# A change to a kernel

A Trainium2 kernel in Tile. Each change is traced through the code before it is run; then its result is given, and at the end why.

## The inputs

From the reference program:

~~~python
D_MODEL = 1024
BATCH = 1
SEQ = 256
DEPTH = 1
GLA_HEADS = 4
GLA_DK = 64
GLA_DV = 128
GLA_LOWRANK = 16
GLA_TAU = 16.0
GLA_CHUNK = 64
MOBA_HEADS = 8
MOBA_DH = 64
MOBA_BLOCK = 256
MOBA_TOPK = 3
MOBA_QCHUNK = 128
REL_BUCKETS = 32
REL_MAX_DIST = 128
MEM_LEN = 256
MEM_HEADS = 4
MEM_DH = 128
N_GROUPS = 4
EXPERTS_PER_GROUP = 8
N_EXPERTS = N_GROUPS * EXPERTS_PER_GROUP
TOPK_IN_GROUP = 2
D_EXPERT = 512
MOE_BLOCK = 128
EPS = 1e-6
GLA_QK = GLA_HEADS * GLA_DK
GLA_V = GLA_HEADS * GLA_DV
MOBA_W = MOBA_HEADS * MOBA_DH
MEM_W = MEM_HEADS * MEM_DH
IN_SPLITS = (GLA_QK, GLA_QK, GLA_V, GLA_V, GLA_LOWRANK, MOBA_W, MOBA_W, MOBA_W, D_MODEL, D_MODEL)
D_IN = sum(IN_SPLITS)
SPLIT_POINTS = tuple(sum(IN_SPLITS[:i + 1]) for i in range(len(IN_SPLITS) - 1))
DEPTH_2 = 2
DIFF_HEADS = 4
DIFF_HEAD_DIM = 64
DIFF_WIDTH = DIFF_HEADS * 2 * DIFF_HEAD_DIM
SB_HEADS = 8
SB_HEAD_DIM = 64
SB_WIDTH = SB_HEADS * SB_HEAD_DIM
IN_COLS = 3 * DIFF_WIDTH + 3 * SB_WIDTH + 2 * D_MODEL
def setup_inputs(seed=0):
    out = dict(first_inputs(seed))
    for name, value in second_inputs(seed + 1).items():
        if name != "x":
            out[name + "_2"] = value
    return out
def setup_inputs(seed=0):
    import zlib
    import numpy as np
    out = dict(_drawn_inputs(seed))
    spreads = {}
    factors = {'g_mem': 4.167,
     'g_cross': 3.888,
     'b_gate_2': 8.0,
     'diff_subln_2': 4.814,
     'norm_ffn_2': 3.074,
     'norm_final_2': 8.043,
     'g_moe': 3.242,
     'b_router_group': 8.0,
     'b_router_expert': 3.523}
    for name, (base, spread) in spreads.items():
        noise = np.random.default_rng([zlib.crc32(name.encode()), seed]).standard_normal(out[name].shape)
        drawn = base * np.exp(spread * noise) if base else spread * noise
        out[name] = __import__('jax').numpy.asarray(drawn.astype(out[name].dtype))
    for name, factor in factors.items():
        out[name] = (out[name] * factor).astype(out[name].dtype)
    return out
~~~

## The kernel

This version passes the check below. Parts that the changes do not touch are left out, as marked.

~~~python
import collections
import functools
import itertools
import math
from contextlib import ExitStack
import numpy as np
import concourse.bass as bass
import concourse.tile as tile
from concourse import mybir
from concourse._compat import with_exitstack
F32 = mybir.dt.float32
F32R = mybir.dt.float32r
I32 = mybir.dt.int32
AF = mybir.ActivationFunctionType
ALU = mybir.AluOpType
AX = mybir.AxisListType
P = 128
T = 256
NT = T // P
D = 1024
KD = D // P
KC = 2
RAW = 4
MOE_RAW = 15
LAG = 3
PAST = 12
E0_DOWN = 44
E0_FIRST = 3
OVER = 11
NATIVE = (3, 8, 13)
NATIVE_FROM = 3
NATIVE_TO = 13
NATIVE_END = ()
EPS = 1e-6
NEG = -1e30
BUCKET_FROM = [16, 19, 21, 24, 27, 31, 35, 40, 46, 52, 59, 67, 77, 87, 99, 113]
def _bucket(d):
    return d if d < 16 else 16 + sum(d >= b for b in BUCKET_FROM) - 1
def make_consts():
    i = np.arange(P)
    s, c = i[:, None], i[None, :]
    f = np.float32
    cols = {}
    cols["ident"] = (s == c).astype(f)
    cols["tri16"] = ((s <= c) & (s // 64 == c // 64)).astype(f) / f(16.0)
    cols["nlincl"] = -(s >= c).astype(f)
    cols["nones"] = -np.ones((P, P), f)
    cols["ones"] = np.ones((P, P), f)
    cols["before"] = (s < c).astype(f)
    cols["kltq"] = (s < c).astype(f)
    cneg = np.where(c <= s, 0.0, NEG).astype(f)
    cols["cneg"] = np.concatenate([np.zeros((P, P), f), cneg, cneg], 1)
    e, r = np.arange(64)[None, :] // 32, np.arange(64)[None, :] % 32
    cols["comb"] = ((s // 64 == e) & (s % 32 == r)).astype(f)
    cols["slots"] = np.broadcast_to(np.arange(32, dtype=f) - f(1000), (P, 32))
    cols["index"] = i.astype(f)[:, None]
    cols["down_from"] = np.broadcast_to(64 - np.arange(32, dtype=f), (P, 32))
    cols["order"] = np.broadcast_to(np.arange(32, dtype=f), (P, 32))
    oh = np.zeros((P, 384), f)
    for j in range(384):
        if j <= 255:
            oh[_bucket(255 - j), j] = 1.0
        else:
            oh[32, j] = NEG
    cols["bucket"] = oh
    inv = (10000.0 ** (-np.arange(0, 64, 2) / 64.0)).astype(f)
    ang = (np.arange(T, dtype=f)[:, None] * inv[None, :]).astype(f)
    cs, sn = np.cos(ang).astype(f), np.sin(ang).astype(f)
    cc = np.concatenate([cs, cs], 1)
    ss = np.concatenate([-sn, sn], 1)
    cols["cos"] = cc.reshape(NT, P, 64).transpose(1, 0, 2).reshape(P, NT * 64)
    cols["sin"] = ss.reshape(NT, P, 64).transpose(1, 0, 2).reshape(P, NT * 64)
    where, at = {}, 0
    for k in sum(GROUPS, ()):
        where[k] = (at, cols[k].shape[1])
        at += cols[k].shape[1]
    table = np.ascontiguousarray(np.concatenate([cols[k] for k in where], 1).astype(f))
    return table, where
GROUPS = (("ident", "ones", "before", "comb", "slots", "index", "down_from", "order"), ("tri16", "bucket"),
          ("cos", "sin", "cneg", "kltq", "nlincl", "nones"))
CONSTS, WHERE = make_consts()
@with_exitstack
def forward(ctx: ExitStack, tc: tile.TileContext, a: dict, out: bass.AP, dbg=None, upto=99):
    nc = tc.nc
    mm = nc.tensor.matmul
    const = ctx.enter_context(tc.tile_pool(name="const", bufs=1))
    big = ctx.enter_context(tc.tile_pool(name="big", bufs=1))
    wraw = ctx.enter_context(tc.tile_pool(name="wraw", bufs=RAW))
    whi = ctx.enter_context(tc.tile_pool(name="whi", bufs=4))
    wlo = ctx.enter_context(tc.tile_pool(name="wlo", bufs=4))
    tmp = ctx.enter_context(tc.tile_pool(name="tmp", bufs=2))
    gbp = ctx.enter_context(tc.tile_pool(name="gbp", bufs=1))
    sml = ctx.enter_context(tc.tile_pool(name="sml", bufs=3))
    psm = ctx.enter_context(tc.tile_pool(name="psm", bufs=4, space=bass.MemoryType.PSUM))
    pst = ctx.enter_context(tc.tile_pool(name="pst", bufs=2, space=bass.MemoryType.PSUM))
    psa = ctx.enter_context(tc.tile_pool(name="psa", bufs=2, space=bass.MemoryType.PSUM))
    dram = ctx.enter_context(tc.tile_pool(name="dram", bufs=1, space=bass.MemoryType.DRAM))
    def new(pool, shape, dt=F32, name="t", **kw):
        return pool.tile(shape, dt, name=name, tag=name, **kw)
    def bcast_rows(ap, n=P):
        return bass.AP(tensor=ap.tensor, offset=ap.offset, ap=[[0, n]] + [list(x) for x in ap.ap])
    x = new(big, [P, NT, D], name="x")
    ctab = {}
    def constants(pool, names, eng):
        first, end = WHERE[names[0]][0], sum(WHERE[names[-1]])
        v = new(pool, [P, end - first], name="c_" + names[0])
        eng.dma_start(out=v, in_=a["consts"][:, first:end])
        for k in names:
            ctab[k] = v[:, WHERE[k][0] - first:sum(WHERE[k]) - first]
    constants(const, GROUPS[0][:1], nc.scalar)
    for t in range(NT):
        nc.sync.dma_start(out=x[:, t], in_=a["x"][0, t * P:(t + 1) * P, :])
    cst = ctab.get
    ident = cst("ident")
    mhalf = new(const, [P, 8], name="mhalf")
    nc.vector.memset(mhalf, -0.5)
    def rstd_of(ss, n, dim, name):
        v = new(sml, [P, 8], name="v_" + name)
        nc.vector.tensor_scalar(v[:, :n], ss, 1.0 / dim, EPS, op0=ALU.mult, op1=ALU.add)
        r = new(sml, [P, 8], name="r_" + name)
        nc.gpsimd.tensor_tensor(r[:, :n], v[:, :n], mhalf[:, :n], op=ALU.pow)
        return r
    def gain(ap, pool=gbp, eng=nc.sync):
        g = new(pool, [P, D], name="gain")
        eng.dma_start(out=g, in_=bcast_rows(ap))
        return g
    def split(pool, shape, name):
        return new(pool, shape, F32R, name=name + "h"), new(pool, shape, F32R, name=name + "l")
    def free(ins):
        return ins
    def transpose_split(src, hi, lo, t, nk, scale=None, order=free):
        ps = new(pst, [P, 4, P], name="tp")
        for k in range(nk):
            order(nc.tensor.transpose(ps[:, k, :], src[:, k * P:(k + 1) * P], ident))
        h, l = hi[:, :, t * P:(t + 1) * P], lo[:, :, t * P:(t + 1) * P]
        if scale is None:
            order(nc.scalar.activation(h, ps[:, :nk], AF.Copy))
            order(nc.vector.tensor_sub(l, ps[:, :nk], h.bitcast(F32)))
        else:
            nc.scalar.activation(h, ps[:, :nk], AF.Copy, scale=scale)
            nc.vector.scalar_tensor_tensor(l, ps[:, :nk], scale, h.bitcast(F32), op0=ALU.mult, op1=ALU.subtract)
    def new_h(pool=big, pre="h"):
        return [split(pool, [P, 4, T], pre + n) for n in "AB"]
    def slices(*halves):
        return [(h[0][:, k], h[1][:, k]) for h in halves for k in range(h[0].shape[1])]
    class Norm:
        def __init__(self, g, pool=big, pre="h"):
            self.g, self.h = g, new_h(pool, pre)
            self.ss = new(sml, [P, 2, NT], name="ss" + pre)
        def feed(self, src, t, half, order=free):
            hs = slice(half * 512, half * 512 + 512)
            xg = new(tmp, [P, 512], name="xg")
            order(nc.vector.tensor_mul(xg, src, self.g[:, hs]))
            transpose_split(xg, *self.h[half], t, 4, order=order)
            sq = new(tmp, [P, 512], name="sq", bufs=1)
            order(nc.scalar.activation(sq, src, AF.Square, accum_out=self.ss[:, half, t:t + 1]))
        def done(self):
            s2 = new(sml, [P, NT], name="s2")
            nc.vector.tensor_add(s2, self.ss[:, 0], self.ss[:, 1])
            self.r = rstd_of(s2, NT, D, "n")
            self.xs = slices(*self.h)
            return self
        def scale(self, t):
            return self.r[:, t:t + 1]
    def norm_rows(src, g, out):
        ss = new(sml, [P, 1], name="ss")
        nc.scalar.activation(out, src, AF.Square, accum_out=ss)
        r = rstd_of(ss, 1, D, "n")
        nc.vector.scalar_tensor_tensor(out, src, r[:, 0:1], g, op0=ALU.mult, op1=ALU.mult)
    def scaled(dst, src, r, eng):
        if eng == "s":
            nc.scalar.activation(dst, src, AF.Copy, scale=r)
        else:
            nc.vector.tensor_scalar(dst, src, r, None, op0=ALU.mult)
    def keep(ins):
        return tc.keep_in_program_order(ins)
    def chunk(pool, tag, kc, n, dt=F32):
        v = new(pool, [P, KC, 512], dt, name=tag, **({"bufs": 2} if tag == "Y" else {}))
        return v if n == 512 else v.rearrange("p k n -> p (k n)")[:, 0:kc * n].rearrange("p (k n) -> p k n", n=n)
    def load(parts, kc, n, pool=wraw, tag="raw"):
        raw = chunk(pool, tag, kc, n)
        at = 0
        for src in parts:
            w = src.shape[1]
            nc.sync.dma_start(out=raw[:, :kc, at:at + w], in_=src.rearrange("(k p) n -> p k n", p=P))
            at += w
        return raw
    def high(raw, kc, n, order=free):
        h = chunk(whi, "wh", kc, n, F32R)
        order(nc.scalar.activation(h[:, :kc], raw[:, :kc], AF.Copy))
        return h
    def low(raw, h, kc, n, order=free):
        l = chunk(wlo, "wl", kc, n, F32R)
        order(nc.vector.tensor_sub(l[:, :kc], raw[:, :kc], h[:, :kc].bitcast(F32)))
        return l
    def halves(raw, kc, n, *order):
        h = high(raw, kc, n, *order)
        return h, low(raw, h, kc, n, *order)
    def wload(parts, kc, n):
        return halves(load(parts, kc, n), kc, n)
    def dense(xs, parts, n, evac, tail=1):
        nk = len(xs)
        ps = [new(psm, [P, 512], name="mm") for _ in range(NT)]
        step = KC if n == 512 else nk
        chunks = [(k0, min(step, nk - k0)) for k0 in range(0, nk, step)]
        def go(t, k0, kc, wh, wl):
            for i, (part, ww) in enumerate(((0, wh), (1, wh), (0, wl))):
                for k in range(kc):
                    mm(ps[t][:, :n], xs[k0 + k][part][:, t * P:(t + 1) * P], ww[:, k, :n],
                       start=(k0 == 0 and i == 0 and k == 0), stop=(k0 + kc == nk and i == 2 and k == kc - 1))
        held = []
# ... lines 212 to 222 left out
    def add_to_x(xs, W, then=None):
        for half in range(2):
            hs = slice(half * 512, (half + 1) * 512)
            def evac(t, ps):
                nc.vector.tensor_add(x[:, t, hs], x[:, t, hs], ps)
                if then:
                    then(x[:, t, hs], t, half)
            dense(xs, [W[:, hs]], 512, evac, tail=3 if half else 1)
    def dump(name, ap):
        if dbg is not None and name in dbg:
            nc.sync.dma_start(out=dbg[name], in_=ap)
    gmix = gain(a["g_mix"][0], eng=nc.gpsimd)
    nc.scalar.preload_act_table_set("natural_log_exp_and_others")
    n1 = Norm(gmix)
    for t in range(NT):
        for half in range(2):
# ... lines 239 to 242 left out
    mp = mix.enter_context(tc.tile_pool(name="mixp", bufs=1))
# ... lines 244 to 283 left out
    def evac(t, pp):
        qk = new(tmp, [P, 512], name="rows")
        scaled(qk, pp, n1.scale(t), "s")
        ps = new(pst, [P, 4, P], name="tp")
        for k in range(4):
            nc.tensor.transpose(ps[:, k, :], qk[:, k * P:(k + 1) * P], ident)
        ts = slice(t * P, (t + 1) * P)
        nc.vector.scalar_tensor_tensor(qe[:, :, ts], ps[:, 0:2], 0.125, qe[:, :, ts], op0=ALU.mult, op1=ALU.mult)
        nc.vector.tensor_mul(ke[:, :, ts], ke[:, :, ts], ps[:, 2:4])
        nc.vector.scalar_tensor_tensor(qi[:, :, ts], ps[:, 0:2], 0.125, qi[:, :, ts], op0=ALU.mult, op1=ALU.mult)
        nc.vector.tensor_mul(kd[:, :, ts], kd[:, :, ts], ps[:, 2:4])
# ... lines 295 to 304 left out
    bdram = dram.tile([8, 384], F32, name="bdram")
    nc.gpsimd.dma_start(out=bdram, in_=brow)
    rdram = dram.tile([P, 8 * 384], F32, name="rdram")
# ... lines 308 to 333 left out
    def rows_into(dst, nrm):
        return lambda t, ps: scaled(dst[:, t], ps, nrm.scale(t), "sv"[t])
# ... lines 336 to 356 left out
    def rows_T(dst, nrm, scale=1.0):
        def evac(t, pp):
            qm = new(tmp, [P, 512], name="rows")
            scaled(qm, pp, nrm.scale(t), "vs"[t])
            ps = new(pst, [P, 4, P], name="tp")
            for k in range(4):
                nc.tensor.transpose(ps[:, k, :], qm[:, k * P:(k + 1) * P], ident)
            nc.scalar.activation(dst[:, :, t * P:(t + 1) * P], ps, AF.Copy, scale=scale)
        return evac
# ... lines 366 to 388 left out
    for t in range(NT):
        nc.sync.dma_start(out=mem[:, t], in_=a["mem"][0, t * P:(t + 1) * P, :])
    nmem = Norm(gain(a["g_mem"]), mp, "m")
    for half in range(2):
        for t in range(NT):
            nmem.feed(mem[:, t, half * 512:half * 512 + 512], t, half)
    nmem.done()
    def softmax_scores(h, ps, qT, kT, rows, j):
        mm(ps[:, 0:256], qT[rows, j, P:2 * P], kT[rows, j, 0:256], start=True, stop=True)
        mm(ps[:, 256:384], qT[rows, j, 0:P], kT[rows, j, 0:P], start=True, stop=True)
# ... lines 399 to 409 left out
    def transpose_probs(p, pool):
        ps = new(pst, [P, 512], name="tp")
        for b in range(3):
            nc.tensor.transpose(ps[:, b * P:(b + 1) * P], p[:, b * P:(b + 1) * P], ident)
        pT = new(pool, [P, 3, P], name="pT", bufs=2)
        nc.any.tensor_copy(pT, ps[:, 0:384].rearrange("p (b q) -> p b q", b=3))
        return pT
# ... lines 417 to 426 left out
    for t in range(NT):
# ... lines 428 to 430 left out
        transpose_split(om, *omT, t, 4)
    kTc = new(big, [P, 4, T], name="kTc")
    vc = new(big, [P, NT, 512], name="vc")
    w_ckv = a["w_ckv"][0]
    dense(nmem.xs, [w_ckv[:, 0:512]], 512, rows_T(kTc, nmem))
    dense(nmem.xs, [w_ckv[:, 512:1024]], 512, rows_into(vc, nmem))
    rg = new(mp, [P, NT, 512], name="rg")
    dense(n1.xs, [w_in[:, 1024:1536]], 512, rows_into(rg, n1))
    zg = new(mp, [P, 2, NT, D], name="zg")
    def gates(nrm, zg, W, base, bias=None):
        for i in range(4):
            def evac(t, ps):
                dst = zg[:, i // 2, t, (i % 2) * 512:(i % 2) * 512 + 512]
                if bias is None:
                    scaled(dst, ps, nrm.scale(t), "s")
                else:
                    nc.vector.scalar_tensor_tensor(dst, ps, nrm.scale(t), bias[:, i * 512:(i + 1) * 512], op0=ALU.mult, op1=ALU.add)
            dense(nrm.xs, [W[:, base + 512 * i:base + 512 * (i + 1)]], 512, evac)
    def gate_tanh(zg):
        for i in range(2):
            nc.scalar.activation(zg[:, i], zg[:, i], AF.Tanh, scale=0.5)
    def merge(pool, zg, o1, o2, names, W1, W2, Wout, then):
        for half in range(2):
            hs = slice(half * 512, (half + 1) * 512)
            def evac(t, ps):
                nc.vector.scalar_tensor_tensor(zg[:, 0, t, hs], zg[:, 0, t, hs], 1.0, ps, op0=ALU.add, op1=ALU.mult)
            dense(slices(o1), [W1[:, hs]], 512, evac)
        halves = []
        for half in range(2):
# ... lines 460 to 462 left out
            def evac(t, ps):
                nc.vector.scalar_tensor_tensor(zg[:, 1, t, hs], zg[:, 1, t, hs], 1.0, ps, op0=ALU.add, op1=ALU.mult)
                nc.vector.tensor_add(zg[:, 0, t, hs], zg[:, 0, t, hs], zg[:, 1, t, hs])
                transpose_split(zg[:, 0, t, hs], *m, t, 4, scale=0.5)
            dense(slices(o2), [W2[:, hs]], 512, evac, tail=2 if half else 1)
        add_to_x(slices(*halves), Wout, then)
    gates(n1, zg, w_in, 3088)
    ogT = split(mp, [P, 4, T], "mA")
    for t in range(NT):
        th = new(mp, [P, 512], name="th", bufs=2)
        nc.scalar.activation(th, rg[:, t], AF.Tanh, scale=0.5)
        nc.vector.scalar_tensor_tensor(th, th, 1.0, rg[:, t], op0=ALU.add, op1=ALU.mult)
        nc.vector.tensor_mul(th, th, gglab)
        nc.vector.tensor_mul(og[:, t], og[:, t], th)
        transpose_split(og[:, t], *ogT, t, 4, scale=0.5)
    gate_tanh(zg)
    n2 = Norm(gain(a["g_cross"][0]))
    merge(mp, zg, ogT, omT, ("mA", "mB"), a["w_proj_gla"][0], a["w_proj_moba"][0], a["w_out"][0], n2.feed)
    n2.done()
    mix.close()
    rawstack = ExitStack()
    rowp = rawstack.enter_context(tc.tile_pool(name="rowp", bufs=1, reuse_waits="tile"))
    moeraw = rawstack.enter_context(tc.tile_pool(name="moeraw", bufs=MOE_RAW, reuse_waits="tile"))
    def finish():
        for t in range(NT):
            nc.sync.dma_start(out=out[0, t * P:(t + 1) * P, :], in_=x[:, t])
    if upto <= 1:
        return finish()
    with tc.tile_pool(name="crossp", bufs=1, reuse_waits="tile") as cp:
        qTc = new(cp, [P, 4, T], name="qTc")
        dense(n2.xs, [a["w_cq"][0]], 512, rows_T(qTc, n2, 128.0 ** -0.5), tail=2)
        oT = split(cp, [P, 4, T], "ocT")
        pm = []
        for h in range(4):
            ps = new(psm, [P, NT, T], name="mm")
            for t in range(NT):
                mm(ps[:, t], qTc[:, h, t * P:(t + 1) * P], kTc[:, h], start=True, stop=True)
            nm = new(sml, [P, NT], name="nm")
            nc.vector.tensor_reduce(nm, ps, axis=AX.X, op=ALU.max, negate=True)
            p = new(cp, [P, NT, T], name="pc", bufs=4)
            sm = new(sml, [P, NT], name="sm")
            for t in range(NT):
                nc.scalar.activation(p[:, t], ps[:, t], AF.Exp, bias=nm[:, t:t + 1], accum_out=sm[:, t:t + 1])
            rc = new(sml, [P, NT], name="rc")
            nc.vector.reciprocal(rc, sm)
            for t in range(NT):
                nc.vector.tensor_scalar(p[:, t], p[:, t], rc[:, t:t + 1], None, op0=ALU.mult)
            pm.append(p)
        for h in range(4):
            p = pm[h]
            pt = new(pst, [P, NT, T], name="tp")
            for b in range(2):
                for t in range(NT):
                    nc.tensor.transpose(pt[:, b, t * P:(t + 1) * P], p[:, t, b * P:(b + 1) * P], ident)
            pT = new(cp, [P, NT, T], name="pTc", bufs=2)
            nc.any.tensor_copy(pT, pt)
            po = new(psa, [P, 512], name="at")
            for b in range(2):
                mm(po[:, 0:T], vc[:, b, h * P:(h + 1) * P], pT[:, b], start=(b == 0), stop=(b == 1))
            nc.scalar.activation(oT[0][:, h], po[:, 0:T], AF.Copy)
            nc.vector.tensor_sub(oT[1][:, h], po[:, 0:T], oT[0][:, h].bitcast(F32))
        gmoe = gain(a["g_moe"][0])
        xgm = new(cp, [P, NT, D], name="xgm")
        ssm = new(sml, [P, 2, NT], name="ssm")
        hTf = [new(big, [P, 4, T], F32R, name=n).bitcast(F32) for n in ("hAh", "hBh")]
        pl = []
        def logits(t, half):
            for k in range(4 * half, 4 * half + 4):
                keep(mm(pl[t][:, 0:36], hTf[half][:, k % 4, t * P:(t + 1) * P], wr[:, k], start=(k == 0), stop=(k == KD - 1)))
        def feed_moe(src, t, half):
            hs = slice(half * 512, half * 512 + 512)
            if half and t == 0:
                pl.extend(new(psm, [P, 512], name="mm") for _ in range(NT))
                for i in range(NT):
                    logits(i, 0)
            nc.vector.tensor_mul(xgm[:, t, hs], src, gmoe[:, hs])
            ps = new(pst, [P, 4, P], name="tp")
            for k in range(4):
                keep(nc.tensor.transpose(ps[:, k, :], xgm[:, t, half * 512 + k * P:half * 512 + (k + 1) * P], ident))
            sq = new(tmp, [P, 512], name="sq", bufs=1)
            nc.scalar.activation(sq, src, AF.Square, accum_out=ssm[:, half, t:t + 1])
            nc.scalar.copy(hTf[half][:, :, t * P:(t + 1) * P], ps)
            if half and t:
                logits(0, 1)
        xr = new(rowp, [P, NT, D], name="xr")
        wr = new(rowp, [P, KD, 36], name="wr")
        nc.gpsimd.dma_start(out=wr[:, :, 0:4], in_=a["w_router_group"][0].rearrange("(k p) n -> p k n", p=P))
        nc.gpsimd.dma_start(out=wr[:, :, 4:36], in_=a["w_router_expert"][0].rearrange("(k p) n -> p k n", p=P))
        rb = new(rowp, [P, 36], name="rb")
        nc.gpsimd.dma_start(out=rb[:, 0:4], in_=bcast_rows(a["b_router_group"][0]))
        nc.gpsimd.dma_start(out=rb[:, 4:36], in_=bcast_rows(a["b_router_expert"][0]))
        add_to_x(slices(oT), a["w_co"][0], feed_moe)
        ss = new(sml, [P, NT], name="s2")
        nc.vector.tensor_add(ss, ssm[:, 0], ssm[:, 1])
        rm = rstd_of(ss, NT, D, "m")
        logits(1, 1)
        lg = new(rowp, [P, NT, 36], name="lg")
        for t in range(NT):
            nc.vector.scalar_tensor_tensor(lg[:, t], pl[t][:, 0:36], rm[:, t:t + 1], rb, op0=ALU.mult, op1=ALU.add)
        for t in range(NT):
            keep(nc.scalar.activation(xr[:, t], xgm[:, t], AF.Copy, scale=rm[:, t:t + 1]))
    if upto <= 2:
        return finish()
    moe = ExitStack()
    mp = moe.enter_context(tc.tile_pool(name="moep", bufs=1, reuse_waits="tile"))
    mp2 = moe.enter_context(tc.tile_pool(name="moep2", bufs=1, reuse_waits="tile"))
    shared = [(big, "hAl"), (big, "hAh"), (big, "hBh")] + [(wraw, "raw")] * RAW
    free = [(moeraw, "raw")] * MOE_RAW + [(big, n) for n in ("kTc", "vc", "hBl")] + [(gbp, "gain")]
    raws = itertools.chain(shared[3:] + free + shared[:1], [(mp, "Y")] * 2, shared[3:] + free + shared[:1], itertools.cycle(shared[3:] + free + shared[:3]))
    closing = []
    def nextraw():
        return next(v for v in raws if not closing or v[0] not in (big, gbp) or v[1] in ("kTc", "vc"))
    wg, wu, wd = a["w_exp_gate"][0], a["w_exp_up"][0], a["w_exp_down"][0]
    def product(lhs, W, nk):
        acc = [new(psa, [P, 512], name="at") for _ in range(NT)]
        for k0 in range(0, nk, KC):
            raw = load([W[k0 * P:(k0 + KC) * P, :]], KC, 512, *nextraw())
            for t in range(NT):
                for k in range(KC):
                    keep(mm(acc[t], lhs(k0 + k, t), raw[:, k], start=(k0 + k == 0), stop=(k0 + k == nk - 1)))
                yield
        return acc
    e0 = []
    def expert0():
        def rows(k, t):
            return hTf[k // 4][:, k % 4, t * P:(t + 1) * P]
        acc = yield from product(rows, wg[0], KD)
        yield
        h0 = new(mp, [P, NT, 512], name="Y", bufs=2)
        for t in range(NT):
            keep(nc.scalar.activation(h0[:, t], acc[t], AF.Sigmoid, scale=rm[:, t:t + 1]))
            keep(nc.vector.scalar_tensor_tensor(h0[:, t], acc[t], rm[:, t:t + 1], h0[:, t], op0=ALU.mult, op1=ALU.mult))
        acc = yield from product(rows, wu[0], KD)
        yield
        for t in range(NT):
            keep(nc.vector.scalar_tensor_tensor(h0[:, t], acc[t], rm[:, t:t + 1], h0[:, t], op0=ALU.mult, op1=ALU.mult))
        yield
        hT0 = new(mp, [P, 4, T], name="Y", bufs=2)
        for t in range(NT):
            ps = new(pst, [P, 4, P], name="tp")
            for k in range(4):
                keep(nc.tensor.transpose(ps[:, k, :], h0[:, t, k * P:(k + 1) * P], ident))
            keep(nc.scalar.copy(hT0[:, :, t * P:(t + 1) * P], ps))
        e0.append(hT0)
    def expert0_down():
        hT0 = e0[0]
        for half in range(2):
            hs = slice(half * 512, (half + 1) * 512)
            acc = yield from product(lambda k, t: hT0[:, k, t * P:(t + 1) * P], wd[0, :, hs], 4)
            for t in range(NT):
                keep(nc.vector.scalar_tensor_tensor(x[:, t, hs], acc[t], wt[:, t, 0:1], x[:, t, hs], op0=ALU.mult, op1=ALU.add))
    side = expert0()
    for _ in range(E0_FIRST):
        next(side)
    def s3(name, n):
        return new(mp, [P, NT, n], name=name)
    def b3(v, n):
        return v.to_broadcast([P, NT, n])
    counting = new(rowp, [P, 2, P], F32R, name="counting")
    before, ones = counting[:, 0], counting[:, 1]
    nc.gpsimd.tensor_copy(before, cst("before"))
    nc.gpsimd.tensor_copy(ones, cst("ones"))
    def each(v):
        return v.rearrange("p t (g o) -> p t g o", o=1).to_broadcast([P, NT, 4, 8])
    def by_group(v):
        return v.rearrange("p t (g e) -> p t g e", g=4)
    tt, stt = nc.vector.tensor_tensor, nc.vector.scalar_tensor_tensor
    order, down_from = cst("order"), cst("down_from")
    def first_max(v, n, name, op=ALU.is_equal):
        m, at, mi, oh = s3("m" + name, 1), s3("at" + name, n), s3("mi" + name, 1), s3("oh" + name, n)
        nc.vector.tensor_reduce(m, v, axis=AX.X, op=ALU.max)
        for t in range(NT):
            stt(at[:, t], v[:, t], m[:, t], down_from[:, 0:n], op0=ALU.is_equal, op1=ALU.mult)
        nc.vector.tensor_reduce(mi, at, axis=AX.X, op=ALU.max)
        keep(tt(oh, at, b3(mi, n), op=op))
        return m, oh
    gm, others = first_max(lg[:, :, 0:4], 4, "g", ALU.not_equal)
    em = s3("em", 32)
    stt(by_group(em), each(others), NEG, by_group(lg[:, :, 4:36]), op0=ALU.mult, op1=ALU.add)
    m1, oh1 = first_max(em, 32, "a")
    em2 = s3("em2", 32)
    stt(em2, oh1, -3e38, em, op0=ALU.mult, op1=ALU.add)
    m2, oh2 = first_max(em2, 32, "b")
    am = new(mp, [P, NT, 32], F32R, name="am")
    keep(tt(am, oh1, oh2, op=ALU.add))
    pk = new(psm, [P, NT, 32], name="mm")
    keep(mm(pk[:, 0], before, am[:, 0], start=True, stop=True))
    keep(mm(pk[:, 1], before, am[:, 1], start=True, stop=False))
    keep(mm(pk[:, 1], ones, am[:, 0], start=False, stop=True))
    key = s3("key", 32)
    keep(stt(key, am.bitcast(F32), -1000.0, pk, op0=ALU.mult, op1=ALU.add))
    xs2 = [new(mp, [P, KD, 3, 2, 32], F32R, name="xs%d" % i) for i in range(2)]
    hs2 = []
    for v in xs2:
        nc.gpsimd.memset(v[:, :, 1].bitcast(F32), 0.0)
    comb = cst("comb")
    slots = cst("slots")
    sels, Yg, sT = {}, {}, {}
    UNITS = [(1 + 2 * u, 2 + 2 * u) for u in range(7)] + [(15,)] + [(2 * u, 2 * u + 1) for u in range(8, 16)]
    last = len(UNITS) - 1
    agenda, clock = collections.defaultdict(list), [0]
    def at(n, fn, *args):
        if n <= 0:
            fn(*args)
        else:
            agenda[clock[0] + n].append((fn, args))
    def tick():
        clock[0] += 1
        for fn, args in agenda.pop(clock[0], ()):
            fn(*args)
    def flush():
        while agenda:
            tick()
    def select(u):
        n = sum(len(v) for v in UNITS[u:u + 2])
        e0 = UNITS[u][0]
        sel = sels[u] = new(mp2, [P, NT, 4, 32], name="sel")
        if n < 4:
            nc.gpsimd.memset(sel[:, :, n:], 0.0)
        keep(tt(sel[:, :, 0:n], key[:, :, e0:e0 + n].rearrange("p t (e o) -> p t e o", o=1).to_broadcast([P, NT, n, 32]),
                slots[:, None, None, :].to_broadcast([P, NT, n, 32]), op=ALU.is_equal))
    def take(u, k0):
        ps = new(pst, [P, 4, 2, 2, 32], name="tp")
        for k in range(4):
            for t in range(NT):
                keep(mm(ps[:, k].rearrange("p u e r -> p (u e r)"), xr[:, t, (k0 + k) * P:(k0 + k + 1) * P],
                        sels[u][:, t].rearrange("p e r -> p (e r)"), start=(t == 0), stop=(t == NT - 1)))
        return ps
    def put(k0, ps, units=(0, 1)):
        views = [(xs2[i][:, k0:k0 + 4, 0::2], ps[:, :, i]) for i in units]
        for v, src in views:
            keep(nc.scalar.copy(v[:, :, :, 0], src))
        for v, src in views:
            keep(tt(v[:, :, :, 1], src, v[:, :, :, 0].bitcast(F32), op=ALU.subtract))
    def gather(u, first, step, lag):
        select(u)
        for i in range(2):
            at(first + step * i, lambda k0: at(lag, put, k0, take(u, k0)), 4 * i)
# ... lines 701 to 723 left out
    wodram = dram.tile([16, T], F32, name="wodram")
    iddram = dram.tile([17], I32, name="iddram")
    def past_slots():
# ... lines 727 to 754 left out
        nc.gpsimd.dma_start(out=iddram.rearrange("(o n) -> o n", o=1), in_=ids)
    def parts(xf, e, nk, last, acc, W, col):
        def go(k0, *ww):
            for w in ww:
                for k in range(KC):
                    lhs = xf[:, k0 + k, e * 64:e * 64 + P]
                    keep(mm(acc, lhs.bitcast(F32) if len(ww) == 1 else lhs, w[:, k],
                            start=(e == 0 and k0 == 0 and w is ww[0] and k == 0),
                            stop=(e == last and k0 + KC == nk and w is ww[-1] and k == KC - 1)))
        return [(W[k0 * P:(k0 + KC) * P, col:col + 512], functools.partial(go, k0)) for k0 in range(0, nk, KC)]
    ahead, ready = collections.deque(), collections.deque()
    def stream(chunks, unit, native=NATIVE):
        for i, (src, go) in enumerate(chunks):
            if ready:
                go(*ready.popleft())
            else:
                raw = ahead.popleft() if ahead else load([src], KC, 512, *nextraw())
                go(*([raw] if i in native and NATIVE_FROM <= unit <= NATIVE_TO else halves(raw, KC, 512, keep)))
            tick()
    def flat(v):
        return v.rearrange("p k a b c -> p k (a b c)")
# ... lines 776 to 787 left out
        def turn():
            for t in range(NT):
                nc.tensor.transpose(ps[:, t * P:(t + 1) * P], selw[:, t].rearrange("p e d r -> p (e d r)"), ident)
            at(LAG, read)
        def read():
            sT[u] = new(mp, [P, T], name="selT", bufs=4)
            keep(nc.scalar.copy(sT[u], ps[:, 0:T]))
        at(2, turn)
    def up_chunks(u, G=None, U=None):
        return [c for e, x_ in enumerate(UNITS[u]) for acc, W in ((G, wg), (U, wu))
                for c in parts(flat(xs2[u % 2]), e, KD, len(UNITS[u]) - 1, acc, W[x_], 0)]
    def up(u):
        G, U = new(psm, [P, 512], name="mm"), new(psm, [P, 512], name="mm")
        at(2 if u else PAST, weights, u)
        stream(up_chunks(u, G, U), u)
        gu = [new(tmp, [P, 512], name="rows") for _ in range(2)]
        ps = new(psm, [P, 2, 4, 64], name="mm")
        def read(i, v):
            keep(nc.scalar.copy(gu[i], v))
            for k in range(4):
                keep(mm(ps[:, i, k], gu[i][:, k * P:(k + 1) * P], comb, start=True, stop=True))
        def hidden():
            if u < 2:
                hs2.append(new(mp, [P, 4, 3, 2, 32], F32R, name="hs%d" % u))
                nc.gpsimd.memset(hs2[u][:, :, 1].bitcast(F32), 0.0)
            hs = hs2[u % 2]
            hid = new(mp2, [P, 4, 64], name="hid")
            keep(nc.scalar.activation(hid, ps[:, 0], AF.Sigmoid))
            keep(nc.vector.tensor_mul(hid, hid, ps[:, 0]))
            keep(nc.vector.tensor_mul(hid, hid, ps[:, 1]))
            hv = hid.rearrange("p k (e r) -> p k e r", e=2)
            keep(nc.scalar.copy(hs[:, :, 0::2, 0], hv))
            keep(tt(hs[:, :, 0::2, 1], hv, hs[:, :, 0::2, 0].bitcast(F32), op=ALU.subtract))
        at(LAG - 4, read, 0, G)
        at(LAG, read, 1, U)
        at(LAG + 2, hidden)
    def down_chunks(u, Y=(None, None)):
        return [c for e, x_ in enumerate(UNITS[u]) for half in range(2)
                for c in parts(flat(hs2[u % 2]), e, 4, len(UNITS[u]) - 1, Y[half], wd[x_], half * 512)]
    def down(u):
        Y = [new(psa, [P, 512], name="at") for _ in range(2)]
        stream(down_chunks(u, Y), u)
        Yg[u] = new(mp, [P, 2, 512], name="Y", bufs=2)
        for half in range(2):
            at(LAG - 2 + 2 * half, lambda *v: keep(nc.scalar.copy(*v)), Yg[u][:, half], Y[half])
    def scatter(units, first, step, lag):
        def piece(t, half):
            hs = slice(half * 512, (half + 1) * 512)
            ps = new(pst, [P, 512], name="tp")
            for i, u in enumerate(units):
                mm(ps, sT[u][:, t * P:(t + 1) * P], Yg[u][:, half], start=(i == 0), stop=(i == len(units) - 1))
            at(lag, read, t, half, hs, ps)
        def read(t, half, hs, ps):
            keep(nc.vector.tensor_add(x[:, t, hs], x[:, t, hs], ps))
        for half in range(2):
            for t in range(NT):
                at(first + step * (2 * half + t), piece, t, half)
    def to_all(v):
        ps = new(pst, [P, 512], name="tp")
        keep(mm(ps, cst("ones")[0:1], v[0:1], start=True, stop=True))
        at(LAG, lambda: keep(nc.scalar.copy(v, ps)))
    def overflow():
        n = nc.values_load(ids[0:1, 16:17], min_val=0, max_val=15)
        hTo = [new(big, [P, 4, T], F32R, name=v).bitcast(F32) for v in ("hAh", "hBh")]
        hh = new(big, [P, 4, T], F32R, name="hAl").bitcast(F32)
        with tc.For_i(0, n, 1) as i:
            idt = new(mp, [1, 1], I32, name="idt")
            nc.sync.dma_start(out=idt, in_=iddram[bass.ds(i, 1)].rearrange("(o n) -> o n", o=1))
            for t in range(NT):
                for half in range(2):
                    hs = slice(half * 512, half * 512 + 512)
                    ps = new(pst, [P, 4, P], name="tp")
                    for k in range(4):
                        nc.tensor.transpose(ps[:, k, :], xr[:, t, half * 512 + k * P:half * 512 + (k + 1) * P], ident)
                    nc.scalar.copy(hTo[half][:, :, t * P:(t + 1) * P], ps)
            wot = new(mp, [P, NT], name="wot")
            nc.sync.dma_start(out=wot, in_=wodram[bass.ds(i, 1)].rearrange("o (t p) -> p (o t)", p=P))
            e = nc.values_load(idt[0:1, 0:1], min_val=0, max_val=31)
            for j in range(4):
                js = slice(j * P, (j + 1) * P)
                pg_, pu_ = new(psa, [P, 512], name="at"), new(psa, [P, 512], name="at")
                for ps, W in ((pg_, wg), (pu_, wu)):
                    ww = new(wraw, [P, KD, P], name="raw")
                    nc.sync.dma_start(out=ww, in_=W[bass.ds(e, 1), :, js].rearrange("o (k p) n -> p (o k) n", p=P))
                    for k in range(KD):
                        mm(ps[:, 0:T], ww[:, k], hTo[k // 4][:, k % 4], start=(k == 0), stop=(k == KD - 1))
                sg = new(tmp, [P, 512], name="rows")
                nc.scalar.activation(sg[:, 0:T], pg_[:, 0:T], AF.Sigmoid)
                nc.vector.tensor_mul(sg[:, 0:T], sg[:, 0:T], pg_[:, 0:T])
                nc.vector.tensor_mul(hh[:, j], sg[:, 0:T], pu_[:, 0:T])
            for half in range(2):
                hsl = slice(half * 512, (half + 1) * 512)
                py = [new(psa, [P, 512], name="at") for _ in range(NT)]
                for k0 in range(0, 4, KC):
                    ww = new(wraw, [P, KC, 512], name="raw")
                    nc.sync.dma_start(out=ww, in_=wd[bass.ds(e, 1), k0 * P:(k0 + KC) * P, hsl].rearrange("o (k p) n -> p (o k) n", p=P))
                    for t in range(NT):
                        for k in range(KC):
                            mm(py[t], hh[:, k0 + k, t * P:(t + 1) * P], ww[:, k], start=(k0 + k == 0), stop=(k0 + k == 3))
                for t in range(NT):
                    stt(x[:, t, hsl], py[t], wot[:, t:t + 1], x[:, t, hsl], op0=ALU.mult, op1=ALU.add)
    def spread(side, step=1):
        if next(side, at) is not at:
            at(step, spread, side, step)
    first = [load([src], KC, 512, *nextraw()) for src, _ in up_chunks(0)[:4]]
    firsth = [high(v, KC, 512, keep) for v in first]
    select(0)
    taken = [take(0, k0) for k0 in (0, 4)]
    for i in range(2):
        ready.append((firsth[i], low(first[i], firsth[i], KC, 512, keep)))
    for i in range(2):
        put(4 * i, taken[i], (0,))
    for i in range(2, 4):
        ready.append((firsth[i], low(first[i], firsth[i], KC, 512, keep)))
    for i in range(2):
        at(2, put, 4 * i, taken[i], (1,))
    at(LAG + 1, spread, shares())
    spread(side, 2)
    at(PAST, spread, past_slots(), LAG)
    at(E0_DOWN, spread, expert0_down())
    for u in range(last + 1):
        if u == last:
            closing.append(True)
            gf, g12 = new(gbp, [P, D], name="gain"), new(mp, [P, D], name="xs0")
            nc.gpsimd.dma_start(out=gf[0:1], in_=bcast_rows(a["g_final"], 1))
            nc.gpsimd.dma_start(out=g12[0:1], in_=bcast_rows(a["norm_attn_2"][0], 1))
            nc.gpsimd.tensor_tensor(g12[0:1], g12[0:1], gf[0:1], op=ALU.mult)
            for i, (v, half) in enumerate(itertools.product((gf, g12), range(2))):
                at(4 + 2 * i, to_all, v[:, half * 512:half * 512 + 512])
        up(u)
        if u == OVER:
            for (src, _), v in zip(down_chunks(u - 1) + up_chunks(u + 1), itertools.takewhile(lambda v: v not in shared, raws)):
                ahead.append(load([src], KC, 512, *v))
            overflow()
        if u % 2 and u < last:
            gather(u + 1, 1, 2, 3)
        if u:
            down(u - 1)
            if u % 2 == 0:
                scatter([u - 2, u - 1], LAG + 2, 3, 2)
    sums = [[new(psm, [P, 512], name="mm") for _ in range(NT)] for _ in range(2)]
    Y = [new(psa, [P, 512], name="at") for _ in range(2)]
    Yg[last] = new(mp, [P, 2, 512], name="Y", bufs=2)
    n3 = Norm(g12)
    ss2 = new(sml, [P, 2, NT], name="ss2")
    def hs(half):
        return slice(half * 512, half * 512 + 512)
    def add(t, half, u):
        lhs, rhs = (ident, x[:, t, hs(half)]) if u is None else (sT[u][:, t * P:(t + 1) * P], Yg[u][:, half])
        keep(mm(sums[half][t], lhs, rhs, start=(u is None), stop=(u == last)))
    def rows_out(half):
        keep(nc.scalar.copy(Yg[last][:, half], Y[half]))
    both = [(t, half) for half in range(2) for t in range(NT)]
    for i, v in enumerate(both):
        at(1 + i, add, *v, None)
        at(5 + i, add, *v, last - 1)
    at(5, rows_out, 0)
    chunks = down_chunks(last, Y)
    stream([chunks[i] for i in (0, 1, 4, 5, 2, 3, 6, 7)], NATIVE_TO, NATIVE_END)
    rows_out(1)
    flush()
    xg, tp = {}, {}
    def feed(v):
        t, half = v
        xg[v] = new(tmp, [P, 512], name="xg")
        keep(nc.vector.tensor_mul(xg[v], sums[half][t], g12[:, hs(half)]))
    def turn(v):
        tp[v] = new(pst, [P, 4, P], name="tp")
        for k in range(4):
            keep(nc.tensor.transpose(tp[v][:, k, :], xg[v][:, k * P:(k + 1) * P], ident))
    def place(v, part):
        t, half = v
        h, l = (w[:, :, t * P:(t + 1) * P] for w in n3.h[half])
        if part == 0:
            keep(nc.scalar.activation(h, tp[v], AF.Copy))
        else:
            keep(nc.vector.tensor_sub(l, tp[v], h.bitcast(F32)))
    def store(v):
        t, half = v
        keep(nc.scalar.copy(x[:, t, hs(half)], sums[half][t]))
    a0, a1, b0, b1 = both
    for v in (a0, a1):
        add(*v, last)
        store(v)
        feed(v)
    turn(a0)
    add(*b0, last)
    place(a0, 0)
    place(a0, 1)
    turn(a1)
    add(*b1, last)
    store(b0)
    feed(b0)
    place(a1, 0)
    place(a1, 1)
    turn(b0)
    store(b1)
    feed(b1)
    place(b0, 0)
    place(b0, 1)
    turn(b1)
    place(b1, 0)
    place(b1, 1)
    for t, half in both:
        sq = new(tmp, [P, 512], name="sq", bufs=1)
        nc.scalar.activation(sq, x[:, t, hs(half)], AF.Square, accum_out=n3.ss[:, half, t:t + 1])
    n3.done()
    for t, half in both:
        v = x[:, t, hs(half)]
        nc.vector.tensor_mul(v, v, gf[:, hs(half)])
        sq = new(tmp, [P, 512], name="sq", bufs=1)
        nc.scalar.activation(sq, v, AF.Square, accum_out=ss2[:, half, t:t + 1])
    s2 = new(sml, [P, NT], name="s2")
    nc.vector.tensor_add(s2, ss2[:, 0], ss2[:, 1])
    nc.vector.tensor_mul(s2, s2, n3.r[:, 0:NT])
    nc.vector.tensor_mul(s2, s2, n3.r[:, 0:NT])
    r2 = rstd_of(s2, NT, D, "f")
    for t in range(NT):
        nc.vector.tensor_scalar(x[:, t], x[:, t], n3.scale(t), None, op0=ALU.mult)
    r12 = new(sml, [P, 8], name="r12")
    nc.vector.tensor_mul(r12[:, 0:NT], n3.r[:, 0:NT], r2[:, 0:NT])
    n3.r = r12
    moe.close()
    rawstack.close()
    if upto <= 3:
        return finish()
    const2 = ctx.enter_context(tc.tile_pool(name="const2", bufs=1, reuse_waits="tile"))
    constants(const2, GROUPS[2], nc.gpsimd)
    ct, snt = cst("cos").rearrange("p (t d) -> p t d", t=NT), cst("sin").rearrange("p (t d) -> p t d", t=NT)
    cneg, kltq, nlincl, nones = cst("cneg"), cst("kltq"), cst("nlincl"), cst("nones")
    def heads8(v):
        return v.rearrange("p (h d) -> p h d", h=8)
    def layer(l, nrm, nxt):
        lam_init = 0.8 - 0.6 * math.exp(-0.3 * l)
        W = a["w_in_2"][l]
        tc.keep_in_program_order(nc.scalar.preload_act_table_set("natural_log_exp_and_others"))
        with tc.tile_pool(name="attp%d" % l, bufs=1, reuse_waits="tile") as ap:
            lp = new(ap, [P, 4, 64], name="lp")
            nc.gpsimd.dma_start(out=lp, in_=bcast_rows(a["diff_lambda_2"][l]))
            lq = new(ap, [P, 2, 64], name="lq")
            nc.vector.tensor_mul(lq, lp[:, 0::2], lp[:, 1::2])
            nlam = new(ap, [P, 2], name="nlam")
            nc.vector.tensor_reduce(nlam, lq, axis=AX.X, op=ALU.add)
            nc.scalar.activation(nlam, nlam, AF.Exp)
            nc.vector.tensor_sub(nlam[:, 0:1], nlam[:, 1:2], nlam[:, 0:1])
            nc.vector.tensor_scalar(nlam[:, 0:1], nlam[:, 0:1], -lam_init, None, op0=ALU.add)
            sub = new(ap, [P, P], name="sub")
            nc.gpsimd.dma_start(out=sub, in_=bcast_rows(a["diff_subln_2"][l]))
            nc.vector.tensor_scalar(sub, sub, 1.0 - lam_init, None, op0=ALU.mult)
            bg = new(ap, [P, 2 * D], name="bg")
            nc.gpsimd.dma_start(out=bg, in_=bcast_rows(a["b_gate_2"][l]))
            def to_T(src, dst, t, scale=1.0):
                ps = new(pst, [P, 4, P], name="tp")
                for k in range(4):
                    nc.tensor.transpose(ps[:, k, :], src[:, k * P:(k + 1) * P], ident)
                nc.scalar.activation(dst[:, :, t * P:(t + 1) * P], ps, AF.Copy, scale=scale)
            qkT = [new(ap, [P, 4, T], name=n) for n in ("dqT", "dkT")]
            for i in range(2):
                def evac(t, ps):
                    ra, rb_ = new(tmp, [P, 512], name="rows"), new(ap, [P, 512], name="th", bufs=2)
                    src, a8, b8, r = heads8(ps), heads8(ra), heads8(rb_), nrm.scale(t)
                    def times(o, v, c):
                        nc.vector.scalar_tensor_tensor(o, v, r, c.to_broadcast(list(o.shape)), op0=ALU.mult, op1=ALU.mult)
                    times(a8, src, ct[:, t:t + 1])
                    times(b8[:, :, 0:32], src[:, :, 32:64], snt[:, t:t + 1, 0:32])
                    times(b8[:, :, 32:64], src[:, :, 0:32], snt[:, t:t + 1, 32:64])
                    nc.vector.tensor_add(ra, ra, rb_)
                    to_T(ra, qkT[i], t, scale=0.125 if i == 0 else 1.0)
                dense(nrm.xs, [W[:, 512 * i:512 * (i + 1)]], 512, evac, tail=2 if i == 0 else 1)
            dv = new(ap, [P, NT, 512], name="dv")
            dense(nrm.xs, [W[:, 1024:1536]], 512, rows_into(dv, nrm))
# ... lines 1059 to 1104 left out
            def diag(v):
                return v.rearrange("p (b q) -> p b q", b=3)[:, 0::2]
# ... lines 1107 to 1134 left out
            gate_tanh(zg)
            n5 = Norm(gain(a["norm_ffn_2"][l]))
            merge(ap, zg, odT, osT, ("odT", "osT"), a["w_o_diff_2"][l], a["w_o_sb_2"][l], a["w_out_2"][l], n5.feed)
            n5.done()
        Wf = a["w_ffn_in_2"][l]
        F = Wf.shape[1] // 2
        NF = F // P
        with tc.tile_pool(name="ffnp%d" % l, bufs=1, reuse_waits="tile") as fp:
            gT = split(fp, [P, NF, T], "gT")
            for b in range(F // 256):
                def evac(t, ps):
                    sg = new(tmp, [P, 512], name="rows")[:, 0:256]
                    r = n5.scale(t)
                    nc.scalar.activation(sg, ps[:, 0:256], AF.Sigmoid, scale=r)
                    nc.vector.scalar_tensor_tensor(sg, ps[:, 0:256], r, sg, op0=ALU.mult, op1=ALU.mult)
                    nc.vector.scalar_tensor_tensor(sg, ps[:, 256:512], r, sg, op0=ALU.mult, op1=ALU.mult)
                    transpose_split(sg, gT[0][:, 2 * b:2 * b + 2], gT[1][:, 2 * b:2 * b + 2], t, 2)
# ... lines 1152 to 1155 left out
        return n6.done() if n6 else None
    n4 = layer(0, n3, lambda: Norm(gain(a["norm_attn_2"][1])))
    if upto <= 4:
        return finish()
    class Last:
        def __init__(self):
            self.g = gain(a["norm_final_2"])
            self.ss = new(sml, [P, 2, NT], name="ssl")
        def feed(self, src, t, half):
            sq = new(tmp, [P, 512], name="sq", bufs=1)
            nc.scalar.activation(sq, src, AF.Square, accum_out=self.ss[:, half, t:t + 1])
            nc.vector.tensor_mul(src, src, self.g[:, half * 512:half * 512 + 512])
            if half:
                s2 = new(sml, [P, 1], name="sl2")
                nc.vector.tensor_add(s2, self.ss[:, 0, t:t + 1], self.ss[:, 1, t:t + 1])
                r = rstd_of(s2, 1, D, "l")
                nc.vector.tensor_scalar(x[:, t], x[:, t], r[:, 0:1], None, op0=ALU.mult)
                nc.sync.dma_start(out=out[0, t * P:(t + 1) * P, :], in_=x[:, t])
        def done(self):
            return None
    layer(1, n4, Last)
_INS = ['x', 'mem', 'g_mem', 'rel_bias', 'g_mix', 'w_in', 'w_alpha_up', 'b_alpha', 'g_gla_head', 'w_proj_gla',
# ... lines 1178 to 1181 left out
def kernel(**inputs):
# ... lines 1183 to 1186 left out
    for name in _INS + ["consts"]:
        v = CONSTS if name == "consts" else np.ascontiguousarray(inputs[name])
        arrays[f"in_{name}_dram"] = v
        args[name] = nc.dram_tensor(f"in_{name}_dram", v.shape, mybir.dt.from_np(v.dtype), kind="ExternalInput").ap()
    out = nc.dram_tensor("out_dram", (1, T, D), F32, kind="ExternalOutput").ap()
# ... lines 1192 to 1196 left out
~~~

## The check

Each version is built for the chip and then run in the instruction-level simulator with its race detector on. The run must end, and the outputs must be finite and agree with the reference within bounds. A version can fail by a data race, a semaphore race, a deadlock, NaN or inf, wrong values, a read of memory that it has not written, or a refusal by the build. The simulator fills memory that was never written with NaN and refuses most reads of bytes that still belong to an earlier tile. Tile gives a tile its slot at its first write; tiles of one tag take their slots in the order in which the code first writes them, while other ready work may be reordered; a deadlock over slots is found when the kernel is built.

## Change 1, to the kernel above

~~~diff
--- before.py
+++ after.py
@@ -27,6 +27,7 @@
 E0_DOWN = 44
 E0_FIRST = 3
 OVER = 11
+GAINS = 8
 NATIVE = (3, 8, 13)
 NATIVE_FROM = 3
 NATIVE_TO = 13
@@ -908,12 +909,13 @@
     for u in range(last + 1):
         if u == last:
             closing.append(True)
-            gf, g12 = new(gbp, [P, D], name="gain"), new(mp, [P, D], name="xs0")
+        if u == last - 1:
+            gf, g12 = new(gbp, [P, D], name="gain"), chunk(moeraw, "raw", KC, 512).rearrange("p k n -> p (k n)")
             nc.gpsimd.dma_start(out=gf[0:1], in_=bcast_rows(a["g_final"], 1))
             nc.gpsimd.dma_start(out=g12[0:1], in_=bcast_rows(a["norm_attn_2"][0], 1))
             nc.gpsimd.tensor_tensor(g12[0:1], g12[0:1], gf[0:1], op=ALU.mult)
             for i, (v, half) in enumerate(itertools.product((gf, g12), range(2))):
-                at(4 + 2 * i, to_all, v[:, half * 512:half * 512 + 512])
+                at(GAINS + 2 * i, to_all, v[:, half * 512:half * 512 + 512])
         up(u)
         if u == OVER:
             for (src, _), v in zip(down_chunks(u - 1) + up_chunks(u + 1), itertools.takewhile(lambda v: v not in shared, raws)):
@@ -941,11 +943,11 @@
     for i, v in enumerate(both):
         at(1 + i, add, *v, None)
         at(5 + i, add, *v, last - 1)
-    at(5, rows_out, 0)
     chunks = down_chunks(last, Y)
     stream([chunks[i] for i in (0, 1, 4, 5, 2, 3, 6, 7)], NATIVE_TO, NATIVE_END)
+    flush()
+    rows_out(0)
     rows_out(1)
-    flush()
     xg, tp = {}, {}
     def feed(v):
         t, half = v
~~~

### Trace

1. The diff, hunk by hunk.
   - `GAINS = 8` is a new tick offset.
   - The allocation of `gf` (gbp, tag "gain", bufs=1) and `g12` moves from `u == last` to `u == last - 1`. `g12` leaves tag "xs0" of `mp` for tag "raw" of `moeraw` (15 slots). `closing.append(True)` stays at `u == last`.
   - The four `to_all` calls move from ticks 4, 6, 8, 10 to 8, 10, 12, 14, on pst "tp" (2 slots).
   - `at(5, rows_out, 0)` goes. `flush()` now precedes `rows_out(0)` and `rows_out(1)`, touching `Yg[last]` and the psa "at" banks.

2. Unit numbers. `UNITS` has 7 pairs, one single `(15,)` and 8 pairs, so 16 units and `last` = 15. The new allocation happens at u = 14, before `up(14)`. A pair's `up` has 2·2·4 = 16 chunks and its `down` has 2·2·2 = 8.

3. Shape of `g12`. `chunk` with n = 512 returns `[P, 2, 512]` fp32, and the rearrange gives `[P, 1024]`. That matches `g12[:, hs(half)]` and `g12[0:1]`. Row 0 is written by the DMA and multiplied on GpSimd from SBUF, then `to_all` fills all 128 rows from row 0. Operands are legal, and every row is written before `feed` reads it.

4. PSUM "tp" in unit 14. `to_all` takes a tile at ticks 8, 10, 12, 14 and copies it at 11, 13, 15, 17. The third tile follows the first copy at 11, and the fourth follows the second at 13. Scatter of `[12, 13]` is scheduled only after `down(13)`. `weights` is partly left out; its visible `turn` and `read` come at ticks 4 and 7. Two slots suffice by the printed lines.

5. Who else asks for tag "gain" while `gf` lives? `free` ends with `(gbp, "gain")`, and `nextraw` skips gbp only once `closing` is non-empty. In the old order `closing` was filled just before `gf` was made. Now it is empty through all of `up(14)` and `down(13)`. Whether a draw there lands on "gain" needs a count.

6. Layout of `raws`. Segment one: 4 wraw + 19 free + 1 = 24 entries. Two "Y" entries follow, then 24 more, so the cycle starts at index 50. Its period is 4 + 19 + 3 = 26. Offsets: 0–3 wraw, 4–18 moeraw, 19 kTc, 20 vc, 21 hBl, 22 gain, 23 hAl, 24 hAh, 25 hBh.

7. Draws up to the `OVER` block. Expert 0 takes 4 + 4 + 4 = 12. `up(0..11)` covers 23 experts, 184 chunks. `down(0..9)` covers 19 experts, 76 chunks. The sum is 272, and (272 − 50) mod 26 = 14. `takewhile` passes offsets 14–22, nine tiles, then consumes and drops offset 23. The nine only replace later draws, so the net effect is one extra entry.

8. Draws before `up(14)`. 12 + 27·8 + 25·4 = 328, plus the dropped one = 329. (329 − 50) mod 26 = 19. So `up(14)` draws kTc, vc, hBl, then gain: its fourth chunk runs `load([src], KC, 512, gbp, "gain")`. An error of one or two in the count would not matter, since `up(14)` and `down(13)` together draw 24 consecutive entries from offset 19.

9. What that tile waits for. gbp has one slot for "gain", and `gf` is first written by its DMA earlier in the code. The fourth chunk's tile can get the slot only after the last access of `gf`, which is `nc.vector.tensor_mul(v, v, gf[:, hs(half)])` after the loop. That multiply reads `x` stored from `sums`, whose matmuls use `Yg[last - 1]` and `Yg[last]` and so follow the expert matmuls of units 14 and 15 on TensorE. The fourth chunk's matmuls into `G` of unit 14 come before those and need the tile. The cycle is: tile → release of `gf` → final sums → kept matmul of chunk four → tile. No reordering breaks it.

10. Remaining places. `g12` pins one of 15 moeraw slots to the end; the other raw tiles are short-lived, so 14 keep turning over. `feed` reads `g12` before `rawstack.close()`. With `flush()` first, `add(..., last - 1)` is all issued by the end, and both `rows_out` calls precede `add(*v, last)`, which reads `Yg[last]`. `Y` is complete once `stream` has ended. These close.

11. Weighing. The one fault is the "gain" slot requested by the weight ring while `gf` holds it, certain on every schedule and met while slots are assigned. The forecast is a slot deadlock reported by the build.

Verdict before the run: it deadlocks (chance of passing: 3 in 100).

### Result

The version deadlocked.

~~~text
DeadlockException: Deadlock detected!
Tile gain_6492 (needed by I-6493, InstDMACopy from kernel.py::186) is waiting for a slot of tag 'gain' (without tag= or offset=, a tile's tag is its name) of pool 'gbp' (bufs=1); all of that tag's slots are held by gain_6449.
Tile raw_6747 (needed by I-6748, InstDMACopy from kernel.py::186) is waiting for a slot of tag 'raw' (without tag= or offset=, a tile's tag is its name) of pool 'moeraw' (bufs=15); all of that tag's slots are held by raw_6450, raw_6581, raw_6593, raw_6604, raw_6616, raw_6627, raw_6647, raw_6658, raw_6668, raw_6683, raw_6687, raw_6703, raw_6713, raw_6723, raw_6736.
Tile raw_6784 (needed by I-6785, InstDMACopy from kernel.py::186) is waiting for a slot of tag 'raw' (without tag= or offset=, a tile's tag is its name) of pool 'wraw' (bufs=4); all of that tag's slots are held by raw_6536, raw_6548, raw_6558, raw_6570.
Tile kTc_7013 (needed by I-7014, InstDMACopy from kernel.py::186) is waiting for a slot of tag 'kTc' (without tag= or offset=, a tile's tag is its name) of pool 'big' (bufs=1); all of that tag's slots are held by kTc_6761.
Tile vc_7037 (needed by I-7038, InstDMACopy from kernel.py::186) is waiting for a slot of tag 'vc' (without tag= or offset=, a tile's tag is its name) of pool 'big' (bufs=1); all of that tag's slots are held by vc_6772.
If the tiles on a line above must be live at the same time, raise bufs= for their tag or give some of them another tag.
  line 1194, in kernel: with tile.TileContext(nc) as tc:
~~~

## Trying a fix

Steps 5, 8 and 9 found it: gain_6492 is unit 14's fourth weight chunk, gain_6449 is `gf`, and the other lines queue behind that chunk. The change left `closing.append(True)` at `u == last`; the filter must start before `gf` is made, at `last - 1`.

~~~diff
--- before.py
+++ after.py
@@ -908,7 +908,6 @@
     at(E0_DOWN, spread, expert0_down())
     for u in range(last + 1):
-        if u == last:
+        if u == last - 1:
             closing.append(True)
-        if u == last - 1:
             gf, g12 = new(gbp, [P, D], name="gain"), chunk(moeraw, "raw", KC, 512).rearrange("p k n -> p (k n)")
             nc.gpsimd.dma_start(out=gf[0:1], in_=bcast_rows(a["g_final"], 1))
~~~

From unit 14 on, `nextraw` skips "gain" and the h tags, so no weight waits for `gf`. Weights keep four `wraw` slots, kTc, vc and fourteen of the fifteen `moeraw` slots beside `g12`, all released in consumption order. The earlier "gain" chunks end before `gf`. The remaining risk is a fault hidden behind the deadlock, in the left-out `weights` lines or the later `rows_out(0)`; the printed ticks and slots show none. Chance of passing: 86 in 100.

The patched version passed the check.

The pass confirms that closing the ring's filter at `last - 1` removes the deadlock, and the patch cures the fault for the check; it was not run on a chip. "the filter must start before `gf` is made" is too strict: before `up(14)` draws its fourth chunk is enough. The patch gives up `hAl`, `hAh`, `hBh` and `hBl` as weight buffers during `up(14)` and `down(13)`. The early `gf` and `g12` and the moved `flush()` stay.

## Why change 1 failed

With bufs=1, a later tile of a tag waits until the last access of the earlier one, so a ring that hands out slots must not give a tag to a chunk while the tile that holds the slot has an access that can only come after that chunk's own use. The message about the single slot gives the rule, and `nextraw` with `closing` applies it. Before the change, `closing` was filled immediately before the gain tile was made, so no weight chunk drawn after it could ask for its slot.

On a chip. The build stops while the instructions are being ordered, so no program exists and nothing reaches a chip.

The trace in hindsight. The forecast was right. Steps 5 to 9 decided it, and they hold.

Step 9 took the long route to the cycle; the kept `to_all` matmul on `gf` at tick 8 already closes it. Step 4 rested partly on the left-out `weights`. The first build stopped before it could settle the "tp" count or the moved `rows_out`; the patched version keeps both and passes the check.

To carry over. When a change moves the making of a long-lived tile earlier, check that the flag keeping other users off its tag moves with it. Where a ring hands out slots, count its position over the newly opened interval.
